# A change to a kernel

A Trainium2 kernel in Tile. Each change is traced through the code before it is run; then its result is given, and at the end why.

## The inputs

From the reference program:

~~~python
D_MODEL = 2048
BATCH = 1
SEQ = 512
DEPTH = 1
N_META = 16
BLOCK = 128
N_PAD = BLOCK - N_META
WINDOW = 128
ATT_HEADS = 16
ATT_KV_HEADS = 4
ATT_GROUP = ATT_HEADS // ATT_KV_HEADS
ATT_HEAD_DIM = D_MODEL // 32
ATT_WIDTH = ATT_HEADS * ATT_HEAD_DIM
ATT_KV_WIDTH = ATT_KV_HEADS * ATT_HEAD_DIM
ML_HEADS = 4
ML_V_DIM = D_MODEL // 8
ML_QK_DIM = ML_V_DIM // 2
ML_WIDTH = ML_HEADS * ML_V_DIM
ML_QK_WIDTH = ML_HEADS * ML_QK_DIM
CONV_WIDTH = 4
GATE_SOFTCAP = 15.0
IN_SIZES = (ATT_WIDTH, ATT_KV_WIDTH, ATT_KV_WIDTH,
            ML_QK_WIDTH, ML_QK_WIDTH, ML_WIDTH,
            ML_WIDTH, ML_HEADS, ML_HEADS)
IN_COLS = sum(IN_SIZES)
MIX_WIDTH = ATT_WIDTH + ML_WIDTH
D_FF = 4 * D_MODEL
N_BUCKETS = 32
MAX_DISTANCE = 128
EPS = 1e-6
NEG = -1e30
kernel_name = "hymba_swa_sink_mlstm_sqrelu"
_drawn_inputs = setup_inputs
def setup_inputs(seed: int = 0) -> dict:
    key = jax.random.key(seed)
    ks = jax.random.split(key, 16)
    f32 = jnp.float32
    nrm = lambda k, shape, s: jax.random.normal(k, shape, f32) * s
    return {
        "x": nrm(ks[0], (BATCH, SEQ, D_MODEL), 1.0),
        "meta_tokens": nrm(ks[1], (N_META, D_MODEL), 1.0),
        "w_in": nrm(ks[2], (DEPTH, D_MODEL, IN_COLS), D_MODEL ** -0.5),
        "conv_w": nrm(ks[3], (DEPTH, CONV_WIDTH, 2 * ML_QK_WIDTH), CONV_WIDTH ** -0.5),
        "conv_b": nrm(ks[4], (DEPTH, 2 * ML_QK_WIDTH), 0.01),
        "b_igate": nrm(ks[5], (DEPTH, ML_HEADS), 0.1),
        "b_fgate": jnp.linspace(3.0, 6.0, ML_HEADS, dtype=f32)[None] + nrm(ks[6], (DEPTH, ML_HEADS), 0.1),
        "attn_sinks": nrm(ks[7], (DEPTH, ATT_HEADS), 0.5),
        "rel_bias": nrm(ks[8], (N_BUCKETS, ATT_HEADS), 0.5),
        "mh_norm": 1.0 + nrm(ks[9], (DEPTH, ML_WIDTH), 0.02),
        "w_out": nrm(ks[10], (DEPTH, MIX_WIDTH, D_MODEL), MIX_WIDTH ** -0.5),
        "norm_mix": 1.0 + nrm(ks[11], (DEPTH, D_MODEL), 0.02),
        "norm_mlp": 1.0 + nrm(ks[12], (DEPTH, D_MODEL), 0.02),
        "w_up": nrm(ks[13], (DEPTH, D_MODEL, D_FF), D_MODEL ** -0.5),
        "w_down": nrm(ks[14], (DEPTH, D_FF, D_MODEL), D_FF ** -0.5),
        "norm_final": 1.0 + nrm(ks[15], (D_MODEL,), 0.02),
    }
def setup_inputs(seed=0):
    import zlib
    import numpy as np
    out = dict(_drawn_inputs(seed))
    spreads = {}
    factors = {'conv_b': 64.0,
     'b_igate': 25.133,
     'attn_sinks': 185.72,
     'mh_norm': 64.652,
     'norm_mix': 4.198,
     'norm_mlp': 10.885,
     'norm_final': 20.753}
    for name, (base, spread) in spreads.items():
        noise = np.random.default_rng([zlib.crc32(name.encode()), seed]).standard_normal(out[name].shape)
        drawn = base * np.exp(spread * noise) if base else spread * noise
        out[name] = __import__('jax').numpy.asarray(drawn.astype(out[name].dtype))
    for name, factor in factors.items():
        out[name] = (out[name] * factor).astype(out[name].dtype)
    return out
~~~

## The kernel

This version passes the check below. Parts that the changes do not touch are left out, as marked.

~~~python
import math
from contextlib import ExitStack
import numpy as np
import concourse.bass as bass
import concourse.tile as tile
from concourse import mybir
from concourse._compat import with_exitstack
F32 = mybir.dt.float32
F32R = mybir.dt.float32r
AF = mybir.ActivationFunctionType
ALU = mybir.AluOpType
PSUM = bass.MemoryType.PSUM
DRAM = bass.MemoryType.DRAM
P = 128
D = 2048
KT = D // P
SEQ = 512
NB = SEQ // P
META = 16
TOK = META + SEQ
HALF = TOK // 2
HEADS = 16
KV = 4
GRP = 4
HD = 64
MH = 4
MV = 256
FF = 8192
NBUCKET = 32
MAXDIST = 128
EPS = 1e-6
NEG = -1e30
NA0 = 4
WARM = 5
QB = 2
NQ = FF // P // 2
HTOK = SEQ // 2
NS_ = 3
MAN = {mybir.EngineType.PE}
ORDER = (0, 1, 3, 4, 6, 5, 2)
VL = 384
VM = 144
Q0, K0, V0, MQ0, MK0, MV0, MO0, G0 = 0, 1024, 1280, 1536, 2048, 2560, 3584, 4608
C_GMIX, C_GMLP, C_MH, C_CW, C_CB, C_SINK, C_GB, C_II = 0, 16, 32, 40, 72, 80, 96, 104
C_ID, C_TRI, C_MASK, C_ONE = 112, 240, 368, 496
C_N = 624
def q_columns():
    cols = []
    for ct in range(8):
        p, g = divmod(ct, GRP)
        for half in range(2):
            h = (2 * p + half) * GRP + g
            cols += list(range(h * HD, (h + 1) * HD))
    return np.array(cols)
def distance_onehot():
    exact = NBUCKET // 2
# ... lines 57 to 70 left out
def hybrid_layer(ctx, tc, io, out):
    nc = tc.nc
    pe, act, dve, pool, sync = nc.tensor, nc.scalar, nc.vector, nc.gpsimd, nc.sync
    cpool = ctx.enter_context(tc.tile_pool(name="cpool", bufs=1))
    wpool = ctx.enter_context(tc.tile_pool(name="wpool", bufs=3))
    xpool = ctx.enter_context(tc.tile_pool(name="xpool", bufs=1))
    gps = ctx.enter_context(tc.tile_pool(name="gps", bufs=4, space=PSUM))
    aps = ctx.enter_context(tc.tile_pool(name="aps", bufs=4, space=PSUM))
    dpool = ctx.enter_context(tc.tile_pool(name="dpool", bufs=1, space=DRAM))
    def bank(shape=(P, 512)):
        return gps.tile(list(shape), F32, tag="g", name="g")
    def abank(shape=(P, 512)):
        return aps.tile(list(shape), F32, tag="a", name="a")
    def xslot(i, shape):
        return xpool.tile(list(shape), F32R, tag=f"s{i}", name=f"s{i}")
    cst = cpool.tile([P, C_N], F32, name="cst")
# ... lines 87 to 94 left out
    mhalf = cpool.tile([P, 8], F32, name="mhalf")
    pool.memset(mhalf[:], -0.5)
    def split(dst_hi, dst_lo, src):
        act.copy(dst_hi, src)
        dve.tensor_tensor(out=dst_lo, in0=src, in1=dst_hi.bitcast(F32), op=ALU.subtract)
    def raw_tile():
        return wpool.tile([P, 2048], F32, tag="raw", name="raw", bufs=2)
    def hi_lo():
        hi = wpool.tile([P, 1024], F32R, tag="whi", name="whi")
        lo = wpool.tile([P, 1024], F32R, tag="wlo", name="wlo")
        return hi, lo
    def units(src):
        raw = raw_tile()
        sync.dma_start(out=raw[:], in_=src)
        for u in range(2):
            hi, lo = hi_lo()
            split(hi[:], lo[:], raw[:, u * 1024 : (u + 1) * 1024])
            yield hi, lo
    def rsqrt_mean(ssq, n, name, width, eps=None):
        v = cpool.tile([P, width], F32, name=name)
        if eps is None:
            pool.tensor_scalar(out=v[:], in0=ssq, scalar1=1.0 / n, scalar2=EPS, op0=ALU.mult, op1=ALU.add)
        else:
            pool.tensor_scalar(out=v[:], in0=ssq, scalar1=1.0 / n, scalar2=None, op0=ALU.mult)
            pool.tensor_tensor(out=v[:], in0=v[:], in1=eps, op=ALU.add)
        pool.tensor_tensor(out=v[:], in0=v[:], in1=mhalf[:, :width], op=ALU.pow)
        return v
    b1 = ExitStack()
    bpool = b1.enter_context(tc.tile_pool(name="bpool", bufs=1))
    qa = [bpool.tile([P, GRP, SEQ], F32, name=f"qa{p}") for p in range(2)]
    mq = bpool.tile([P, MH, SEQ], F32, name="mq")
    mk = bpool.tile([P, MH, TOK], F32, name="mk")
    rbc = bpool.tile([P, TOK], F32, name="rbc")
    xh, xl = [None] * KT, [None] * KT
    wtile = iter(range(64))
    def gemm_wide(bank=bank):
        ps = [bank((P, HALF)) for _ in range(2)]
        for u, (hi, lo) in enumerate(units(io["w1"][next(wtile)])):
# ... lines 133 to 142 left out
    def gemm_real():
        ps = bank()
        for u, (hi, lo) in enumerate(units(io["w1"][next(wtile)])):
            for j in range(8):
                kt = 8 * u + j
                wh, wl = hi[:, j * P : (j + 1) * P], lo[:, j * P : (j + 1) * P]
                xhr, xlr = xh[kt][:, META:], xl[kt][:, META:]
                pe.matmul(ps[:], wh, xhr, start=kt == 0, stop=False)
                pe.matmul(ps[:], wh, xlr, start=False, stop=False)
                pe.matmul(ps[:], wl, xhr, start=False, stop=kt == KT - 1)
        return ps
    groups = [(0, 1), (1, 1)] + [(k, 2) for k in range(2, KT, 2)]
    with tc.tile_pool(name="a0", bufs=1) as a0:
        ps0 = [bank() for _ in range(NA0)]
        warm = a0.tile([P, 256], F32, name="warm", tag="dg")
        dve.memset(warm[:], 0.0)
        act.copy(mhalf[:, :1], mhalf[:, 1:2])
        for _ in range(WARM):
            pe.matmul(ps0[0][:, :256], warm[:, :P], warm[:], start=True, stop=True)
        ssq = cpool.tile([P, NB + 1], F32, name="ssq")
        pool.memset(ssq[:], 1.0)
        def square_sums(b):
            n = P if b < NB else META
            xt = a0.tile([P, D], F32, name="xtok", bufs=2)
            sync.dma_start(out=xt[:n], in_=io["x"][b * P : (b + 1) * P] if b < NB else io["meta"])
            act.activation(xt[:n], xt[:n], AF.Square, accum_out=ssq[:n, b : b + 1])
        for k0, kn in groups:
            xr = a0.tile([P, kn, TOK], F32, name=f"xr{k0}")
# ... lines 171 to 201 left out
        dg = a0.tile([P, NB + 1, P], F32, name="dg", tag="dg")
# ... lines 203 to 211 left out
        rb = a0.tile([P, HEADS], F32, name="rb")
# ... lines 213 to 215 left out
        oh = a0.tile([P, VL + VM], F32, name="oh")
        sync.dma_start(out=oh[:], in_=io["oh"])
        vec = a0.tile([HEADS, VL + VM], F32, name="vec")
# ... lines 219 to 222 left out
        vdram = dpool.tile([HEADS, VL + VM], F32, name="vdram")
        sync.dma_start(out=vdram[:], in_=vec[:])
    def evac_q(ps, ct):
        p, g = divmod(ct, GRP)
        dve.scalar_tensor_tensor(
            out=qa[p][:, g], in0=ps[:], scalar=HD**-0.5, in1=rbc[:, META:], op0=ALU.mult, op1=ALU.mult
        )
    for ct in range(NA0):
        evac_q(ps0[ct], ct)
    def scale_rows(dst, ps):
        for s in range(2):
            sl = slice(s * HALF, (s + 1) * HALF)
            dve.tensor_tensor(out=dst[:, sl], in0=ps[s][:], in1=rbc[:, sl], op=ALU.mult)
    attn = ExitStack()
    apool = attn.enter_context(tc.tile_pool(name="apool", bufs=1, reuse_waits="tile"))
    vtok = apool.tile([P, NB, KV * HD], F32, name="vtok")
    vm = apool.tile([P, GRP, P], F32, name="vm")
    kz = {}
    def k_tile(p, ps):
        ks = apool.tile([P, TOK], F32, name="ks", tag="kv_t", bufs=1)
        scale_rows(ks, ps)
        for half in range(2):
            own, other = slice(half * HD, half * HD + HD), slice((1 - half) * HD, (1 - half) * HD + HD)
            zh, zl = (apool.tile([P, 832], F32R, name=f"kz{half}{i}") for i in range(2))
# ... lines 247 to 257 left out
    def v_tile(p):
        ps = gemm_wide()
        vs = apool.tile([P, TOK], F32, name="vs", tag="kv_t", bufs=1)
        vx = apool.tile([P, GRP, P], F32, name="vx", tag="pt", bufs=4)
# ... lines 262 to 276 left out
    def load_bias(p):
        b0 = apool.tile([P, 2 * GRP, 144], F32, name="b0")
        bb = apool.tile([P, 2 * GRP, 272], F32, name="bb")
        h0 = 2 * p * GRP
        W = VL + VM
        base = vdram[:]
        def win(off, pstep, n):
            return bass.AP(
                tensor=base.tensor, offset=base.offset + h0 * W + off,
                ap=[[pstep, P], [W, 2 * GRP], [1, n]],
            )
# ... lines 288 to 292 left out
    def attend(p, n):
# ... lines 294 to 297 left out
        pm = apool.tile([P, 2, GRP, META], F32, name="pm")
        m0 = 0 if n == 0 else 2 * P
        for half in range(2):
            kv = 2 * p + half
            pr = apool.tile([P, GRP, width], F32, name="pr", tag="pr", bufs=2)
            st = apool.tile([P, 5, GRP], F32, name="st", tag="st", bufs=4)
            mx, mn, es, den, rec = (st[:, i] for i in range(5))
            own, other = slice(half * HD, half * HD + HD), slice((1 - half) * HD, (1 - half) * HD + HD)
            qs = apool.tile([P, GRP, P], F32R, name="qs", tag="qs", bufs=QB)
# ... lines 307 to 339 left out
        for half in range(2):
# ... lines 341 to 343 left out
            own_t = apool.tile([P, GRP, P], F32, name="pt", tag="pt", bufs=4)
# ... lines 345 to 347 left out
            else:
                prev_t = apool.tile([P, GRP, P], F32, name="pt", tag="pt", bufs=4)
# ... lines 350 to 353 left out
                pts.append((own_t, prev_t))
        def keys(i, first, last):
            for half in range(2):
                c = (2 * p + half) * HD
                pe.matmul(
                    o[half * HD : half * HD + HD], vtok[:, n - i, c : c + HD],
                    pts[half][i][:].rearrange("p a b -> p (a b)"), start=first, stop=last,
                )
        def meta_keys(last):
            t = abank((P, P))
            pe.transpose(t[:], pm[:].rearrange("p a b c -> p (a b c)"), ident)
            pt = apool.tile([P, P], F32, name="pt", tag="pt", bufs=4)
            act.copy(pt[:], t[:])
            for g in range(GRP):
                pe.matmul(
                    o[:, g * P : (g + 1) * P], vm[:, g], pt[:], start=False, stop=last and g == GRP - 1
                )
# ... lines 371 to 375 left out
    def conv_tile(c):
        ps = gemm_wide()
        r = bpool.tile([P, TOK + 3], F32, name="cr", tag="cr", bufs=2)
        y = bpool.tile([P, TOK], F32, name="cy", tag="cy", bufs=1)
# ... lines 380 to 401 left out
    NS = NB + 1
    gt = {}
    def gate_tile():
        gr = bpool.tile([P, KT * 8], F32, name="gr")
        gw = bpool.tile([P, KT, 16], F32R, name="gw")
# ... lines 407 to 410 left out
        ps = [bank((P, HALF)) for _ in range(2)]
# ... lines 412 to 418 left out
        g16 = bpool.tile([16, TOK], F32, name="g16", tag="cy", bufs=1)
# ... lines 420 to 427 left out
        G = bpool.tile([P, NS, 8], F32, name="G")
# ... lines 429 to 436 left out
        def small(name):
            return bpool.tile([P, NS, MH], F32, name=name)
        li, lf, t1, t2, z, z2, acc = (small(f"gt{i}") for i in range(7))
# ... lines 440 to 463 left out
        b_, cb, wc, eb = (bpool.tile([P, NS * MH], F32, name=n) for n in ("gb_", "gcb", "gwc", "geb"))
# ... lines 465 to 471 left out
    def open_mlstm(mpool):
        ml["pool"] = mpool
        ml["v"] = mpool.tile([P, NB, MH, MV + 1], F32, name="mv1")
        ml["vm"] = mpool.tile([META, MH, MV + 1], F32, name="mvm")
        ml["C"] = mpool.tile([P, MH, MV + 1], F32, name="C")
        dve.memset(ml["v"][:, :, :, MV:], 1.0)
        dve.memset(ml["vm"][:, :, MV:], 1.0)
    def mv_tile(c):
        h, half = divmod(c, 2)
        ps = gemm_wide()
        vs = ml["pool"].tile([P, TOK], F32, name="mvs", bufs=1)
        scale_rows(vs, ps)
        t = abank((P, NB, P))
        for b in range(NB):
            pe.transpose(t[:, b], vs[:, META + b * P : META + (b + 1) * P], ident)
        act.copy(ml["v"][:, :, h, half * P : (half + 1) * P], t[:])
        t = abank((META, P))
        pe.transpose(t[:], vs[:, :META], ident)
        act.copy(ml["vm"][:, h, half * P : (half + 1) * P], t[:])
    def state_update(s):
# ... lines 492 to 496 left out
        kw = ml["pool"].tile([P, MH, P], F32, name="kw", bufs=1)
        v = ml["vm"] if s == 0 else ml["v"][:, s - 1]
        C = ml["C"]
# ... lines 500 to 512 left out
    def mlstm_block(n):
# ... lines 514 to 517 left out
        db = mp.tile([P, MH, P], F32, name="db", bufs=1)
# ... lines 519 to 525 left out
        e = mp.tile([P, MH, P], F32, name="e", bufs=1)
        qs = mp.tile([P, MH, P], F32, name="qs", bufs=1)
# ... lines 528 to 539 left out
        num = mp.tile([P, MH, MV + 1], F32, name="num", bufs=1)
        st = mp.tile([P, 3, MH], F32, name="mst", bufs=2)
        junk = mp.tile([P, MV], F32, name="mjunk", bufs=1)
# ... lines 543 to 574 left out
    def hm_raw(c):
        h, half = divmod(c, 2)
        return mk[:, h, META:] if half else mq[:, h]
    def mo_evac(c, ps):
        g = ml["pool"].tile([P, SEQ], F32, name=f"mo{c}")
        dve.tensor_tensor(out=g[:], in0=ps[:], in1=rbc[:, META:], op=ALU.mult)
        act.activation(g[:], g[:], AF.Sigmoid)
        return g
# ... lines 583 to 599 left out
    open_mlstm(mls.enter_context(tc.tile_pool(name="mpool", bufs=1, reuse_waits="tile")))
# ... lines 601 to 609 left out
    for kt in range(KT):
        ah[kt], al[kt] = xslot(2 * kt, (P, SEQ)), xslot(2 * kt + 1, (P, SEQ))
        if kt < 8:
            src = qa[kt // GRP][:, kt % GRP]
        else:
            c = kt - 8
            src = gates[c][:]
            dve.scalar_tensor_tensor(
                out=src, in0=hm_raw(c), scalar=mhn[:, c : c + 1], in1=src, op0=ALU.mult, op1=ALU.mult
            )
        split(ah[kt][:], al[kt][:], src)
    mls.close()
    b1.close()
    NJ = 4
    KQ = KT // 2
    hd = [[dpool.tile([P, 512], F32, name=f"hd{j}_{b}") for b in range(NB)] for j in range(NJ)]
    fdram = [dpool.tile([P, 4 * HTOK], F32, name=f"fd{i}") for i in range(NQ)]
    ssh = cpool.tile([P, NB, NJ], F32, name="ssh")
    def square_sum(junk, b, j, src):
        act.activation(junk, src, AF.Square, accum_out=ssh[:, b, j : j + 1])
    def tok_gemm(ps, stat, hi, lo, kts, first, last):
        for j, kt in enumerate(kts):
            wh, wl = hi[:, j * 512 : (j + 1) * 512], lo[:, j * 512 : (j + 1) * 512]
            for b in range(NB):
                a, c = stat(kt, b)
                pe.matmul(ps[b][:], a, wh, start=kt == first, stop=False)
                pe.matmul(ps[b][:], a, wl, start=False, stop=False)
                pe.matmul(ps[b][:], c, wh, start=False, stop=kt == last)
    def mix_stat(kt, b):
        t = slice(b * P, (b + 1) * P)
        return ah[kt][:, t], al[kt][:, t]
    b2s = ExitStack()
    b2 = b2s.enter_context(tc.tile_pool(name="b2", bufs=1, reuse_waits="tile"))
    yh, yl = {}, {}
    for p in ORDER:
        for j in range(2):
            yh[p, j] = b2.tile([P, 2, HTOK], F32R, name=f"yh{p}_{j}")
            yl[p, j] = b2.tile([P, 2, HTOK], F32R, name=f"yl{p}_{j}")
    def sum_tile():
        return b2.tile([P, 1024], F32, name="s", tag="s", bufs=NS_)
    def operand(src):
        w = hi_lo()
        split(w[0][:], w[1][:], src)
        return w
    def w_sum(dst, in0, in1, op):
        dve.tensor_tensor(out=dst[:], in0=in0, in1=in1, op=op)
    def up_quad(quad):
        raws = []
        for i in range(2):
            if quad % 2:
                raw = b2b.tile([P, 2048], F32, name=f"raw{i}")
            else:
                raw = raw_tile()
            sync.dma_start(out=raw[:], in_=io["w3"][quad, i])
            raws.append(raw)
        x11, x12 = raws[0][:, :1024], raws[0][:, 1024:]
        x22, x21 = raws[1][:, :1024], raws[1][:, 1024:]
        s1, s2, s3, s4 = (sum_tile() for _ in range(4))
        nb = abank if quad % 2 else bank
        pa, pb, pc = (nb((P, 2, HTOK)) for _ in range(3))
        pd = nb((P, HTOK))
        def product(p, w, out, q0=0, q1=KQ):
            for q in range(q0, q1):
                wh, wl = (t[:, q * P : (q + 1) * P] for t in w)
                ah_, al_ = yh[p, q // 2][:, q % 2], yl[p, q // 2][:, q % 2]
                pe.matmul(out, wh, ah_, start=q == 0, stop=False)
                pe.matmul(out, wh, al_, start=False, stop=False)
                pe.matmul(out, wl, ah_, start=False, stop=q == KQ - 1)
        pp2, pp6 = pa[:, 1], pd[:]
        if quad == 0:
            pp2, pp6 = pp6, pp2
            w_sum(s1, x21, x22, ALU.add)
            w_sum(s2, s1[:], x11, ALU.subtract)
            w_sum(s4, x12, s2[:], ALU.subtract)
            early = [(p, operand(src), o) for p, src, o in ((0, x11, pa[:, 0]), (1, x12, pp2), (2, s4[:], pc[:, 1]))]
            yield
            product(*early[0], 0, 2)
            yield
            for (p, w, o), q0 in zip(early, (2, 0, 0)):
                product(p, w, o, q0, KQ - 2)
            yield
            for p, w, o in early:
                product(p, w, o, KQ - 2, KQ)
            product(4, operand(s1[:]), pb[:, 1])
            product(3, operand(x22), pc[:, 0])
            w_sum(s3, x11, x21, ALU.subtract)
            product(6, operand(s3[:]), pb[:, 0])
            product(5, operand(s2[:]), pp6)
        else:
            product(0, operand(x11), pa[:, 0])
            product(1, operand(x12), pp2)
            product(3, operand(x22), pc[:, 0])
            w_sum(s1, x21, x22, ALU.add)
            w_sum(s2, s1[:], x11, ALU.subtract)
            product(4, operand(s1[:]), pb[:, 1])
            w_sum(s3, x11, x21, ALU.subtract)
            product(6, operand(s3[:]), pb[:, 0])
            w_sum(s4, x12, s2[:], ALU.subtract)
            product(5, operand(s2[:]), pp6)
            product(2, operand(s4[:]), pc[:, 1])
        d = b2b.tile([P, 4, HTOK], F32, name="d", bufs=2)
        sb = b2b.tile([P, HTOK], F32, name="sb")
        u2 = b2b.tile([P, 1, HTOK], F32, name="u2")
        u = b2b.tile([P, 2, HTOK], F32, name="u")
        act.copy(sb[:], pa[:, 0])
        dve.tensor_tensor(out=d[:, 0], in0=sb[:], in1=pp2, op=ALU.add)
        dve.tensor_tensor(out=u2[:, 0], in0=sb[:], in1=pp6, op=ALU.add)
        dve.tensor_tensor(out=u[:], in0=u2[:].to_broadcast([P, 2, HTOK]), in1=pb[:], op=ALU.add)
        dve.tensor_tensor(out=d[:, 3], in0=u[:, 0], in1=pb[:, 1], op=ALU.add)
        dve.tensor_tensor(out=d[:, 1:3], in0=u[:], in1=pc[:], op=ALU.add)
        flat = d[:].rearrange("p a b -> p (a b)")
        if quad < NQ - 1:
            act.activation(d[:], d[:], AF.Relu)
            act.activation(d[:], d[:], AF.Square)
            act.dma_start(out=fdram[quad][:], in_=flat)
        else:
            dve.scalar_tensor_tensor(out=d[:], in0=d[:], scalar=0.0, in1=d[:], op0=ALU.max, op1=ALU.mult)
            pool.dma_start(out=fdram[quad][:], in_=flat)
    first_quad = up_quad(0)
    with tc.tile_pool(name="b2a", bufs=1, reuse_waits="tile") as b2a:
        for j in range(NJ):
            cols = slice(j * 512, (j + 1) * 512)
            ps = [bank() for _ in range(NB)]
            hs = []
            for r in range(4):
                for u, (hi, lo) in enumerate(units(io["w2"][j, r])):
                    k0 = 4 * r + 2 * u
                    tok_gemm(ps, mix_stat, hi, lo, (k0, k0 + 1), 0, KT - 1)
                hs.append(b2a.tile([P, 512], F32, name=f"hs{r}", bufs=2))
                sync.dma_start(out=hs[r][:], in_=io["x"][r * P : (r + 1) * P, cols])
                if j > 0:
                    pool.tensor_scalar(
                        out=hs[r][:], in0=hs[r][:], scalar1=sc[:, r : r + 1], scalar2=1.0, op0=ALU.mult, op1=ALU.mult
                    )
            y = b2a.tile([P, 4, SEQ], F32, name="y")
            if j == 0:
# ... lines 746 to 753 left out
                epss = cpool.tile([P, NB], F32, name="epss")
# ... lines 755 to 765 left out
            def transposes(i, bs):
                for b in bs:
                    pe.transpose(ts[i][:, b], hs[b][:, i * P : (i + 1) * P], ident)
# ... lines 769 to 790 left out
            t1, t2, t4 = (b2a.tile([P, 2, HTOK], F32, name=f"t{i}")[:] for i in range(3))
# ... lines 792 to 804 left out
    ss2 = cpool.tile([P, NB], F32, name="ss2")
    dve.tensor_reduce(out=ss2[:], in_=ssh[:], op=ALU.add, axis=mybir.AxisListType.X)
    rstd2 = rsqrt_mean(ss2[:], D, "rstd2", NB, epss[:])
    r2 = cpool.tile([P, NB], F32, name="r2")
    pool.tensor_tensor(out=r2[:], in0=rstd2[:], in1=rstd2[:], op=ALU.mult)
    pool.tensor_tensor(out=r2[:], in0=r2[:], in1=sc[:], op=ALU.mult)
    with tc.tile_pool(name="b2b", bufs=1, reuse_waits="tile") as b2b:
        for _ in first_quad:
            pass
        for quad in range(1, NQ):
            for _ in up_quad(quad):
                pass
    b2s.close()
    NC = 8
    FK = FF // P // NC
    FQ = FK // 2
    PLAIN = (0, 1, 7, 3)
    SUMS = (2, 4, 5, 6)
    b3f = ctx.enter_context(tc.tile_pool(name="b3f", bufs=1, reuse_waits="tile"))
    b3r = ctx.enter_context(tc.tile_pool(name="b3r", bufs=1, reuse_waits="tile"))
    b3 = ctx.enter_context(tc.tile_pool(name="b3", bufs=1, reuse_waits="tile"))
    banks = iter(range(1 << 20))
    unit = {}
    xplain, xsums = (14, 15, 0, 1, 2, 3, 4, 5), range(6, 14)
    def gbank(shape=(P, 512)):
        return (bank, abank)[next(banks) // 4 % 2](shape)
    def f_unit(c, pair, f, src):
        shape = (P, 2, HTOK)
        i = 4 * pair + (PLAIN if f in PLAIN else SUMS).index(f)
        if f in PLAIN and c % 2:
            hi, lo = (b3r.tile(list(shape), F32R, name=f"r{i}_{n}") for n in range(2))
        else:
            slot = (xplain if f in PLAIN else xsums)[i]
            hi, lo = (xslot(2 * slot + n, shape) for n in range(2))
        unit[c, pair, f] = hi, lo
        split(hi[:], lo[:], src)
    frs = {}
    def f_load(c, pair):
        if c == pair == 0:
            fr = raw_tile()[:].rearrange("p (u a b) -> p u a b", u=2, a=4)
        else:
            fr = b3f.tile([P, 2, 4, HTOK], F32, name="fr", bufs=2)[:]
        frs[c, pair] = fr
        for u in range(2):
            (sync if c or pair == 0 else pool).dma_start(
                out=fr[:, u].rearrange("p a b -> p (a b)"), in_=fdram[c * FQ + 2 * pair + u][:]
            )
    def f_plain(c, pair):
        for f, i in zip(PLAIN, range(4)):
            f_unit(c, pair, f, frs[c, pair][:, :, i])
    def f_sums(c, pair):
        a11, a12, a21, a22 = (frs[c, pair][:, :, i] for i in range(4))
        s1, s2 = (b3.tile([P, 2, HTOK], F32, name=f"fs{i}")[:] for i in range(2))
        dve.tensor_tensor(out=s1, in0=a21, in1=a22, op=ALU.add)
        dve.tensor_tensor(out=s2, in0=s1, in1=a11, op=ALU.subtract)
        dve.tensor_tensor(out=a12, in0=a12, in1=s2, op=ALU.subtract)
        dve.tensor_tensor(out=a21, in0=a11, in1=a21, op=ALU.subtract)
        for f, src in ((2, a12), (4, s1), (5, s2), (6, a21)):
            f_unit(c, pair, f, src)
    raws_ = iter(range(1, 1 << 20))
    def raw3(src):
        raw = raw_tile() if next(raws_) % 3 < 2 else b3f.tile([P, 2048], F32, name="raw3")
        sync.dma_start(out=raw[:], in_=src)
        return raw
    def add_block(c, j, d):
        for b in range(NB):
            act.activation(d[:, b], d[:, b], AF.Copy, scale=r2[:, b : b + 1])
            pool.dma_start(out=hd[j][b][:], in_=d[:, b], accum_op=ALU.add)
    def f_stat(c, kt, b):
        t = slice(b % 2 * P, b % 2 * P + P)
        q = kt // 2
        hi, lo = unit[c, q // 2, ((0, 1), (7, 3))[b // 2][kt % 2]]
        return hi[:, q % 2, t], lo[:, q % 2, t]
    def down_classic(c, j, done):
        def stat(kt, b):
            return f_stat(c, kt, b)
        ps = [gbank() for _ in range(NB)]
        for r in range(2):
            raw = raw3(io["w4c"][c, j - 2, r])
            for u in range(2):
                hi, lo = operand(raw[:, u * 1024 : (u + 1) * 1024])
                k0 = 4 * r + 2 * u
                tok_gemm(ps, stat, hi, lo, (k0, k0 + 1), 0, FK - 1)
        done(c, j, ps)
    def classic_done(c, j, ps):
        d = b3.tile([P, NB, 512], F32, name="d", bufs=2)
        for b in range(NB):
            act.activation(d[:, b], ps[b][:], AF.Copy, scale=r2[:, b : b + 1])
            pool.dma_start(out=hd[j][b][:], in_=d[:, b], accum_op=ALU.add)
    def down_seven(c, j, done):
        raws = [raw3(io["w4w"][c, j, i]) for i in range(2)]
        y11, y21 = raws[0][:, :1024], raws[0][:, 1024:]
        y22, y12 = raws[1][:, :1024], raws[1][:, 1024:]
        t1, t2, t3, t4 = (b3.tile([P, 1024], F32, name="s", tag="s", bufs=NS_) for _ in range(4))
        ps = {}
        def product(p, w):
            ps[p] = gbank((P, 2, HTOK))
            wh, wl = w
            for t in range(2):
                for q in range(FQ):
                    hi, lo = unit[c, q // 2, p]
                    cols = slice(q * HTOK, (q + 1) * HTOK)
                    a, a2 = (x[:, q % 2, t * P : (t + 1) * P] for x in (hi, lo))
                    pe.matmul(ps[p][:, t], a, wh[:, cols], start=q == 0, stop=False)
                    pe.matmul(ps[p][:, t], a, wl[:, cols], start=False, stop=False)
                    pe.matmul(ps[p][:, t], a2, wh[:, cols], start=False, stop=q == FQ - 1)
        product(0, operand(y11))
        product(1, operand(y21))
        product(2, operand(y22))
        w_sum(t1, y12, y11, ALU.subtract)
        w_sum(t2, y22, t1[:], ALU.subtract)
        product(4, operand(t1[:]))
        w_sum(t3, y22, y12, ALU.subtract)
        product(5, operand(t2[:]))
        w_sum(t4, y21, t2[:], ALU.subtract)
        product(6, operand(t3[:]))
        product(3, operand(t4[:]))
        d = b3.tile([P, NB, 512], F32, name="d", bufs=2)
        sb = b3.tile([P, 2, HTOK], F32, name="sb")
        u0, u1 = (b3.tile([P, 2, HTOK], F32, name=f"u{i}") for i in range(2))
        act.copy(sb[:], ps[0][:])
        def c_out(row, col):
            return d[:, 2 * row : 2 * row + 2, col * HTOK : (col + 1) * HTOK]
        dve.tensor_tensor(out=c_out(0, 0), in0=sb[:], in1=ps[1][:], op=ALU.add)
        dve.tensor_tensor(out=u1[:], in0=sb[:], in1=ps[5][:], op=ALU.add)
        dve.tensor_tensor(out=u0[:], in0=u1[:], in1=ps[6][:], op=ALU.add)
        dve.tensor_tensor(out=u1[:], in0=u1[:], in1=ps[4][:], op=ALU.add)
        dve.tensor_tensor(out=c_out(0, 1), in0=u1[:], in1=ps[2][:], op=ALU.add)
        dve.tensor_tensor(out=c_out(1, 1), in0=u0[:], in1=ps[4][:], op=ALU.add)
        dve.tensor_tensor(out=c_out(1, 0), in0=u0[:], in1=ps[3][:], op=ALU.add)
        done(c, j, d)
    def prepare(c, part):
        for pair in range(2):
            if part == f_plain:
                f_load(c, pair)
            part(c, pair)
    prepare(0, f_plain)
    for c in range(NC - 1):
        if c == 0:
            down_classic(c, 3, classic_done)
            prepare(c, f_sums)
        down_seven(c, 0, add_block)
        down_seven(c, 1, add_block)
        prepare(c + 1, f_plain)
        if c == 0:
            down_classic(c, 2, classic_done)
        else:
            down_seven(c, 2, add_block)
            down_classic(c, 3, classic_done)
        prepare(c + 1, f_sums)
    c = NC - 1
    h1 = [[None] * NJ for _ in range(NB)]
    nf = b3f.tile([P, 2, 4, HTOK], F32, name="fr", bufs=2)[:].rearrange("p a b c -> p (a b c)")
    junk = b3.tile([P, 512], F32, name="junk")
    sync.dma_start(out=nf, in_=io["nf"])
    def load_h1(j):
        for b in range(NB):
            slot = xplain[2 * b + j // 2]
            h1[b][j] = xpool.tile([P, 512], F32, tag=f"s{2 * slot + j % 2}", name=f"h{b}_{j}")
            sync.dma_start(out=h1[b][j][:], in_=hd[j][b][:])
    def add_mlp(src, b, j):
        h = h1[b][j][:]
        dve.scalar_tensor_tensor(out=h, in0=src, scalar=r2[:, b : b + 1], in1=h, op0=ALU.mult, op1=ALU.add)
        square_sum(junk[:], b, j, h)
    def last_done(c, j, blk):
        load_h1(j)
        for b in range(NB):
            add_mlp(blk[b][:] if j == 2 else blk[:, b], b, j)
            dve.tensor_tensor(out=h1[b][j][:], in0=h1[b][j][:], in1=nf[:, j * 512 : (j + 1) * 512], op=ALU.mult)
    down_seven(c, 0, last_done)
    down_seven(c, 1, last_done)
    down_classic(c, 2, last_done)
    load_h1(3)
    wh, wl = [], []
    for r in range(2):
        raw = raw3(io["w4c"][c, 1, r])
        for j in range(4):
            kt = 4 * r + j
            wh.append(xslot(2 * xsums[kt], (P, 512)))
            wl.append(xslot(2 * xsums[kt] + 1, (P, 512)))
            split(wh[kt][:], wl[kt][:], raw[:, j * 512 : (j + 1) * 512])
    for b in range(NB):
        ps = gbank()
        tok = slice(b * P, (b + 1) * P)
        for kt in range(FK):
            a, a2 = f_stat(c, kt, b)
            pe.matmul(ps[:], a, wh[kt][:], start=kt == 0, stop=False)
            pe.matmul(ps[:], a, wl[kt][:], start=False, stop=False)
            pe.matmul(ps[:], a2, wh[kt][:], start=False, stop=kt == FK - 1)
        add_mlp(ps[:], b, 3)
        s1 = b3.tile([P, 1], F32, name=f"s1_{b}")
        dve.tensor_reduce(out=s1[:], in_=ssh[:, b], op=ALU.add, axis=mybir.AxisListType.X)
# ... lines 997 to 1009 left out
def layouts(inputs):
# ... lines 1011 to 1015 left out
    cols = q_columns()
    def kslab(w):
        return w.reshape(KT, P, -1).transpose(1, 0, 2)
# ... lines 1019 to 1024 left out
    tiles += [w_in[:, MO0 + i * P : MO0 + (i + 1) * P] for i in range(8)]
    w1 = np.stack([kslab(t).reshape(P, 2048) for t in tiles])
    wg = kslab(w_in[:, G0 : G0 + 8]).reshape(P, KT * 8)
    w_out = a["w_out"][0]
    w_out = np.concatenate([w_out[cols], w_out[1024:]], axis=0)
    w2 = w_out.reshape(4, 4, P, 4, 512).transpose(3, 0, 2, 1, 4).reshape(4, 4, P, 2048)
    w3 = a["w_up"][0].reshape(4, 2, 2, P, NQ, 2, P)
    w3 = [[w3[:, kh, :, :, :, i].transpose(3, 2, 0, 1, 4).reshape(NQ, P, 1024) for kh in range(2)] for i in range(2)]
    w3 = np.stack(
        [np.concatenate([w3[0][0], w3[0][1]], axis=2), np.concatenate([w3[1][1], w3[1][0]], axis=2)], axis=1
    )
    w4 = a["w_down"][0].reshape(8, 2, 4, P, 4, 512).transpose(0, 4, 1, 3, 2, 5).reshape(8, 4, 2, P, 2048)
    w4c = w4[:, 2:]
    w4q = a["w_down"][0].reshape(8, 4, 2, P, 4, 2, 256)[:, :, :, :, :3]
    w4q = w4q.transpose(0, 4, 2, 5, 3, 1, 6).reshape(8, 3, 2, 2, P, 1024)
    w4w = np.stack(
        [np.concatenate([w4q[:, :, 0, 0], w4q[:, :, 1, 0]], axis=3), np.concatenate([w4q[:, :, 1, 1], w4q[:, :, 0, 1]], axis=3)],
        axis=2,
    )
    cst = np.zeros((P, C_N), f32)
    s = np.arange(P)
    cst[:, C_ID : C_ID + P] = np.eye(P, dtype=f32)
    causal = s[:, None] <= s[None, :]
    cst[:, C_TRI : C_TRI + P] = causal
    cst[:, C_MASK : C_MASK + P] = np.where(causal, f32(0.0), f32(NEG))
    cst[:, C_ONE : C_ONE + P] = 1.0
    cst[:16, C_II : C_II + 8] = np.concatenate([np.eye(8, dtype=f32)] * 2)
    cst[:, C_GMIX : C_GMIX + KT] = a["norm_mix"][0].reshape(KT, P).T
    cst[:, C_GMLP : C_GMLP + KT] = a["norm_mlp"][0].reshape(KT, P).T
    cst[:, C_MH : C_MH + 8] = a["mh_norm"][0].reshape(8, P).T
    cst[:, C_CW : C_CW + 32] = a["conv_w"][0].reshape(4, 8, P).transpose(2, 1, 0).reshape(P, 32)
    cst[:, C_CB : C_CB + 8] = a["conv_b"][0].reshape(8, P).T
    cst[:, C_SINK : C_SINK + HEADS] = a["attn_sinks"][0][None]
    cst[:, C_GB : C_GB + 4] = a["b_igate"][0][None]
    cst[:, C_GB + 4 : C_GB + 8] = a["b_fgate"][0][None]
    nf = np.broadcast_to(a["norm_final"][None], (P, D))
# ... lines 1061 to 1065 left out
def kernel(**inputs):
# ... lines 1067 to 1069 left out
    arrays, io = {}, {}
    for name, v in layouts(inputs).items():
        arrays[f"in_{name}_dram"] = v
        io[name] = nc.dram_tensor(
            f"in_{name}_dram", v.shape, mybir.dt.from_np(v.dtype), kind="ExternalInput"
        ).ap()
    out = nc.dram_tensor("out_0_dram", (SEQ, D), F32, kind="ExternalOutput").ap()
# ... lines 1077 to 1081 left out
~~~

## The check

Each version is built for the chip and then run in the instruction-level simulator with its race detector on. The run must end, and the outputs must be finite and agree with the reference within bounds. A version can fail by a data race, a semaphore race, a deadlock, NaN or inf, wrong values, a read of memory that it has not written, or a refusal by the build. The simulator fills memory that was never written with NaN and refuses most reads of bytes that still belong to an earlier tile. Tile gives a tile its slot at its first write; tiles of one tag take their slots in the order in which the code first writes them, while other ready work may be reordered; a deadlock over slots is found when the kernel is built.

## Change 1, to the kernel above

~~~diff
--- before.py
+++ after.py
@@ -37,7 +37,7 @@
 HTOK = SEQ // 2
 NS_ = 3
 MAN = {mybir.EngineType.PE}
-ORDER = (0, 1, 3, 4, 6, 5, 2)
+ORDER = (0, 1, 5, 4, 6, 2, 3)
 VL = 384
 VM = 144
 Q0, K0, V0, MQ0, MK0, MV0, MO0, G0 = 0, 1024, 1280, 1536, 2048, 2560, 3584, 4608
@@ -623,7 +623,8 @@
     NJ = 4
     KQ = KT // 2
     hd = [[dpool.tile([P, 512], F32, name=f"hd{j}_{b}") for b in range(NB)] for j in range(NJ)]
-    fdram = [dpool.tile([P, 4 * HTOK], F32, name=f"fd{i}") for i in range(NQ)]
+    NC = 8
+    fdram = [[dpool.tile([P, 4, 2, HTOK], F32, name=f"fd{i}_{n}") for n in range(2)] for i in range(NQ // 2)]
     ssh = cpool.tile([P, NB, NJ], F32, name="ssh")
     def square_sum(junk, b, j, src):
         act.activation(junk, src, AF.Square, accum_out=ssh[:, b, j : j + 1])
@@ -666,18 +667,17 @@
         x22, x21 = raws[1][:, :1024], raws[1][:, 1024:]
         s1, s2, s3, s4 = (sum_tile() for _ in range(4))
         nb = abank if quad % 2 else bank
-        pa, pb, pc = (nb((P, 2, HTOK)) for _ in range(3))
-        pd = nb((P, HTOK))
-        def product(p, w, out, q0=0, q1=KQ):
+        def product(p, w, out, q0=0, q1=KQ, start=True):
             for q in range(q0, q1):
                 wh, wl = (t[:, q * P : (q + 1) * P] for t in w)
                 ah_, al_ = yh[p, q // 2][:, q % 2], yl[p, q // 2][:, q % 2]
-                pe.matmul(out, wh, ah_, start=q == 0, stop=False)
-                pe.matmul(out, wh, al_, start=False, stop=False)
-                pe.matmul(out, wl, ah_, start=False, stop=q == KQ - 1)
-        pp2, pp6 = pa[:, 1], pd[:]
+                pe.matmul(out, wh, ah_, start=start and q == 0, stop=False, skip_group_check=True)
+                pe.matmul(out, wh, al_, start=False, stop=False, skip_group_check=True)
+                pe.matmul(out, wl, ah_, start=False, stop=q == KQ - 1, skip_group_check=True)
         if quad == 0:
-            pp2, pp6 = pp6, pp2
+            pa, pb, pc = (nb((P, 2, HTOK)) for _ in range(3))
+            pd = nb((P, HTOK))
+            pp2, pp6 = pd[:], pa[:, 1]
             w_sum(s1, x21, x22, ALU.add)
             w_sum(s2, s1[:], x11, ALU.subtract)
             w_sum(s4, x12, s2[:], ALU.subtract)
@@ -695,36 +695,49 @@
             w_sum(s3, x11, x21, ALU.subtract)
             product(6, operand(s3[:]), pb[:, 0])
             product(5, operand(s2[:]), pp6)
+            d = b2b.tile([P, 4, HTOK], F32, name="d", bufs=2)
+            v = b2b.tile([P, 4, HTOK], F32, name="fs")
+            sb, u2, u = v[:, 2], v[:, 3], v[:, :2]
+            act.copy(sb, pa[:, 0])
+            dve.tensor_tensor(out=d[:, 0], in0=sb, in1=pp2, op=ALU.add)
+            dve.tensor_tensor(out=u2, in0=sb, in1=pp6, op=ALU.add)
+            dve.tensor_tensor(out=u, in0=v[:, 3:].to_broadcast([P, 2, HTOK]), in1=pb[:], op=ALU.add)
+            dve.tensor_tensor(out=d[:, 3], in0=u[:, 0], in1=pb[:, 1], op=ALU.add)
+            dve.tensor_tensor(out=d[:, 1:3], in0=u, in1=pc[:], op=ALU.add)
+            act.activation(d[:], d[:], AF.Relu)
         else:
-            product(0, operand(x11), pa[:, 0])
-            product(1, operand(x12), pp2)
-            product(3, operand(x22), pc[:, 0])
+            X, B = nb((P, HTOK)), nb((P, 2, HTOK))
+            W, Q = B[:, 0], B[:, 1]
+            d = b2b.tile([P, 4, HTOK], F32, name="d", bufs=2)
+            product(0, operand(x11), X[:])
+            act.copy(d[:, 0], X[:])
             w_sum(s1, x21, x22, ALU.add)
             w_sum(s2, s1[:], x11, ALU.subtract)
-            product(4, operand(s1[:]), pb[:, 1])
+            product(1, operand(x12), W)
+            product(5, operand(s2[:]), X[:], start=False)
+            dve.tensor_tensor(out=d[:, 0], in0=d[:, 0], in1=W, op=ALU.add)
+            act.copy(d[:, 2], X[:])
+            product(4, operand(s1[:]), Q)
             w_sum(s3, x11, x21, ALU.subtract)
-            product(6, operand(s3[:]), pb[:, 0])
+            act.copy(d[:, 1], Q)
+            product(6, operand(s3[:]), X[:], start=False)
             w_sum(s4, x12, s2[:], ALU.subtract)
-            product(5, operand(s2[:]), pp6)
-            product(2, operand(s4[:]), pc[:, 1])
-        d = b2b.tile([P, 4, HTOK], F32, name="d", bufs=2)
-        sb = b2b.tile([P, HTOK], F32, name="sb")
-        u2 = b2b.tile([P, 1, HTOK], F32, name="u2")
-        u = b2b.tile([P, 2, HTOK], F32, name="u")
-        act.copy(sb[:], pa[:, 0])
-        dve.tensor_tensor(out=d[:, 0], in0=sb[:], in1=pp2, op=ALU.add)
-        dve.tensor_tensor(out=u2[:, 0], in0=sb[:], in1=pp6, op=ALU.add)
-        dve.tensor_tensor(out=u[:], in0=u2[:].to_broadcast([P, 2, HTOK]), in1=pb[:], op=ALU.add)
-        dve.tensor_tensor(out=d[:, 3], in0=u[:, 0], in1=pb[:, 1], op=ALU.add)
-        dve.tensor_tensor(out=d[:, 1:3], in0=u[:], in1=pc[:], op=ALU.add)
-        flat = d[:].rearrange("p a b -> p (a b)")
-        if quad < NQ - 1:
-            act.activation(d[:], d[:], AF.Relu)
-            act.activation(d[:], d[:], AF.Square)
-            act.dma_start(out=fdram[quad][:], in_=flat)
-        else:
-            dve.scalar_tensor_tensor(out=d[:], in0=d[:], scalar=0.0, in1=d[:], op0=ALU.max, op1=ALU.mult)
-            pool.dma_start(out=fdram[quad][:], in_=flat)
+            act.copy(d[:, 3], X[:])
+            product(2, operand(s4[:]), Q, start=False)
+            dve.tensor_tensor(out=d[:, 3], in0=d[:, 3], in1=d[:, 1], op=ALU.add)
+            act.activation(d[:, 0], d[:, 0], AF.Relu)
+            product(3, operand(x22), X[:], start=False)
+            dve.tensor_tensor(out=d[:, 2], in0=d[:, 2], in1=Q, op=ALU.add)
+            act.activation(d[:, 2:4], d[:, 2:4], AF.Relu)
+            act.activation(d[:, 1], X[:], AF.Relu)
+        act.activation(d[:], d[:], AF.Square)
+        fs = b2b.tile([P, 4, HTOK], F32, name="fs")
+        dve.tensor_tensor(out=fs[:, 0], in0=d[:, 2], in1=d[:, 3], op=ALU.add)
+        dve.tensor_tensor(out=fs[:, 1], in0=fs[:, 0], in1=d[:, 0], op=ALU.subtract)
+        dve.tensor_tensor(out=fs[:, 2], in0=d[:, 2], in1=d[:, 0], op=ALU.subtract)
+        dve.tensor_tensor(out=fs[:, 3], in0=d[:, 1], in1=fs[:, 1], op=ALU.subtract)
+        act.dma_start(out=fdram[quad // 2][0][:, :, quad % 2], in_=d[:])
+        act.dma_start(out=fdram[quad // 2][1][:, :, quad % 2], in_=fs[:])
     first_quad = up_quad(0)
     with tc.tile_pool(name="b2a", bufs=1, reuse_waits="tile") as b2a:
         for j in range(NJ):
@@ -815,9 +828,9 @@
             for _ in up_quad(quad):
                 pass
     b2s.close()
-    NC = 8
     FK = FF // P // NC
     FQ = FK // 2
+    FPOS = (0, 1, 7, 3, 4, 5, 6, 2)
     PLAIN = (0, 1, 7, 3)
     SUMS = (2, 4, 5, 6)
     b3f = ctx.enter_context(tc.tile_pool(name="b3f", bufs=1, reuse_waits="tile"))
@@ -828,42 +841,26 @@
     xplain, xsums = (14, 15, 0, 1, 2, 3, 4, 5), range(6, 14)
     def gbank(shape=(P, 512)):
         return (bank, abank)[next(banks) // 4 % 2](shape)
-    def f_unit(c, pair, f, src):
+    def f_unit(c, pair, f):
         shape = (P, 2, HTOK)
         i = 4 * pair + (PLAIN if f in PLAIN else SUMS).index(f)
-        if f in PLAIN and c % 2:
+        if f in PLAIN and f != 7 and c % 2:
             hi, lo = (b3r.tile(list(shape), F32R, name=f"r{i}_{n}") for n in range(2))
         else:
             slot = (xplain if f in PLAIN else xsums)[i]
             hi, lo = (xslot(2 * slot + n, shape) for n in range(2))
         unit[c, pair, f] = hi, lo
-        split(hi[:], lo[:], src)
-    frs = {}
-    def f_load(c, pair):
-        if c == pair == 0:
-            fr = raw_tile()[:].rearrange("p (u a b) -> p u a b", u=2, a=4)
-        else:
-            fr = b3f.tile([P, 2, 4, HTOK], F32, name="fr", bufs=2)[:]
-        frs[c, pair] = fr
-        for u in range(2):
-            (sync if c or pair == 0 else pool).dma_start(
-                out=fr[:, u].rearrange("p a b -> p (a b)"), in_=fdram[c * FQ + 2 * pair + u][:]
-            )
-    def f_plain(c, pair):
-        for f, i in zip(PLAIN, range(4)):
-            f_unit(c, pair, f, frs[c, pair][:, :, i])
-    def f_sums(c, pair):
-        a11, a12, a21, a22 = (frs[c, pair][:, :, i] for i in range(4))
-        s1, s2 = (b3.tile([P, 2, HTOK], F32, name=f"fs{i}")[:] for i in range(2))
-        dve.tensor_tensor(out=s1, in0=a21, in1=a22, op=ALU.add)
-        dve.tensor_tensor(out=s2, in0=s1, in1=a11, op=ALU.subtract)
-        dve.tensor_tensor(out=a12, in0=a12, in1=s2, op=ALU.subtract)
-        dve.tensor_tensor(out=a21, in0=a11, in1=a21, op=ALU.subtract)
-        for f, src in ((2, a12), (4, s1), (5, s2), (6, a21)):
-            f_unit(c, pair, f, src)
+        pos = FPOS.index(f)
+        fu = b3f.tile([P, 2, HTOK], F32, name="fu", bufs=5)
+        sync.dma_start(out=fu[:], in_=fdram[2 * c + pair][pos // 4][:, pos % 4])
+        split(hi[:], lo[:], fu[:])
+    def prepare(c, fs):
+        for f in fs:
+            for pair in range(2):
+                f_unit(c, pair, f)
     raws_ = iter(range(1, 1 << 20))
     def raw3(src):
-        raw = raw_tile() if next(raws_) % 3 < 2 else b3f.tile([P, 2048], F32, name="raw3")
+        raw = raw_tile() if next(raws_) % 4 < 2 else b3f.tile([P, 2048], F32, name="raw3", bufs=2)
         sync.dma_start(out=raw[:], in_=src)
         return raw
     def add_block(c, j, d):
@@ -880,7 +877,7 @@
             return f_stat(c, kt, b)
         ps = [gbank() for _ in range(NB)]
         for r in range(2):
-            raw = raw3(io["w4c"][c, j - 2, r])
+            raw = raw3(io["w4c"][0, r])
             for u in range(2):
                 hi, lo = operand(raw[:, u * 1024 : (u + 1) * 1024])
                 k0 = 4 * r + 2 * u
@@ -893,68 +890,58 @@
             pool.dma_start(out=hd[j][b][:], in_=d[:, b], accum_op=ALU.add)
     def down_seven(c, j, done):
         raws = [raw3(io["w4w"][c, j, i]) for i in range(2)]
-        y11, y21 = raws[0][:, :1024], raws[0][:, 1024:]
-        y22, y12 = raws[1][:, :1024], raws[1][:, 1024:]
+        y11, y12 = raws[0][:, :1024], raws[0][:, 1024:]
+        y21, y22 = raws[1][:, :1024], raws[1][:, 1024:]
         t1, t2, t3, t4 = (b3.tile([P, 1024], F32, name="s", tag="s", bufs=NS_) for _ in range(4))
-        ps = {}
-        def product(p, w):
-            ps[p] = gbank((P, 2, HTOK))
+        X, W, Q = bank((P, 2, HTOK)), abank((P, 2, HTOK)), abank((P, 2, HTOK))
+        d = b3.tile([P, NB, 512], F32, name="d", bufs=2)
+        def product(p, w, out, start=True):
             wh, wl = w
             for t in range(2):
                 for q in range(FQ):
                     hi, lo = unit[c, q // 2, p]
                     cols = slice(q * HTOK, (q + 1) * HTOK)
                     a, a2 = (x[:, q % 2, t * P : (t + 1) * P] for x in (hi, lo))
-                    pe.matmul(ps[p][:, t], a, wh[:, cols], start=q == 0, stop=False)
-                    pe.matmul(ps[p][:, t], a, wl[:, cols], start=False, stop=False)
-                    pe.matmul(ps[p][:, t], a2, wh[:, cols], start=False, stop=q == FQ - 1)
-        product(0, operand(y11))
-        product(1, operand(y21))
-        product(2, operand(y22))
+                    last = t == 1 and q == FQ - 1
+                    pe.matmul(out[:, t], a, wh[:, cols], start=start and t == q == 0, stop=False, skip_group_check=True)
+                    pe.matmul(out[:, t], a, wl[:, cols], start=False, stop=False, skip_group_check=True)
+                    pe.matmul(out[:, t], a2, wh[:, cols], start=False, stop=last, skip_group_check=True)
+        def c_out(row, col):
+            return d[:, 2 * row : 2 * row + 2, col * HTOK : (col + 1) * HTOK]
+        product(0, operand(y11), X)
+        act.copy(c_out(0, 0), X[:])
         w_sum(t1, y12, y11, ALU.subtract)
         w_sum(t2, y22, t1[:], ALU.subtract)
-        product(4, operand(t1[:]))
-        w_sum(t3, y22, y12, ALU.subtract)
-        product(5, operand(t2[:]))
+        product(1, operand(y21), W)
+        product(5, operand(t2[:]), X, start=False)
+        dve.tensor_tensor(out=c_out(0, 0), in0=c_out(0, 0), in1=W[:], op=ALU.add)
+        act.copy(c_out(0, 1), X[:])
+        w_sum(t3, y12, y22, ALU.subtract)
+        product(4, operand(t1[:]), Q)
+        act.copy(c_out(1, 0), Q[:])
         w_sum(t4, y21, t2[:], ALU.subtract)
-        product(6, operand(t3[:]))
-        product(3, operand(t4[:]))
-        d = b3.tile([P, NB, 512], F32, name="d", bufs=2)
-        sb = b3.tile([P, 2, HTOK], F32, name="sb")
-        u0, u1 = (b3.tile([P, 2, HTOK], F32, name=f"u{i}") for i in range(2))
-        act.copy(sb[:], ps[0][:])
-        def c_out(row, col):
-            return d[:, 2 * row : 2 * row + 2, col * HTOK : (col + 1) * HTOK]
-        dve.tensor_tensor(out=c_out(0, 0), in0=sb[:], in1=ps[1][:], op=ALU.add)
-        dve.tensor_tensor(out=u1[:], in0=sb[:], in1=ps[5][:], op=ALU.add)
-        dve.tensor_tensor(out=u0[:], in0=u1[:], in1=ps[6][:], op=ALU.add)
-        dve.tensor_tensor(out=u1[:], in0=u1[:], in1=ps[4][:], op=ALU.add)
-        dve.tensor_tensor(out=c_out(0, 1), in0=u1[:], in1=ps[2][:], op=ALU.add)
-        dve.tensor_tensor(out=c_out(1, 1), in0=u0[:], in1=ps[4][:], op=ALU.add)
-        dve.tensor_tensor(out=c_out(1, 0), in0=u0[:], in1=ps[3][:], op=ALU.add)
+        product(6, operand(t3[:]), X, start=False)
+        act.copy(c_out(1, 1), X[:])
+        product(2, operand(y22), Q, start=False)
+        dve.tensor_tensor(out=c_out(1, 1), in0=c_out(1, 1), in1=c_out(1, 0), op=ALU.add)
+        product(3, operand(t4[:]), X, start=False)
+        dve.tensor_tensor(out=c_out(0, 1), in0=c_out(0, 1), in1=Q[:], op=ALU.add)
+        act.copy(c_out(1, 0), X[:])
         done(c, j, d)
-    def prepare(c, part):
-        for pair in range(2):
-            if part == f_plain:
-                f_load(c, pair)
-            part(c, pair)
-    prepare(0, f_plain)
+    prepare(0, PLAIN)
+    down_classic(0, 3, classic_done)
+    prepare(0, (5, 4, 6, 2))
     for c in range(NC - 1):
-        if c == 0:
-            down_classic(c, 3, classic_done)
-            prepare(c, f_sums)
-        down_seven(c, 0, add_block)
-        down_seven(c, 1, add_block)
-        prepare(c + 1, f_plain)
-        if c == 0:
-            down_classic(c, 2, classic_done)
-        else:
-            down_seven(c, 2, add_block)
-            down_classic(c, 3, classic_done)
-        prepare(c + 1, f_sums)
+        for j in range(3 if c == 0 else 4):
+            down_seven(c, j, add_block)
+            if j == 1:
+                prepare(c + 1, (0, 1, 3))
+        prepare(c + 1, (5, 4, 6, 2))
+        if c == NC - 2:
+            prepare(c + 1, (7,))
     c = NC - 1
     h1 = [[None] * NJ for _ in range(NB)]
-    nf = b3f.tile([P, 2, 4, HTOK], F32, name="fr", bufs=2)[:].rearrange("p a b c -> p (a b c)")
+    nf = b3f.tile([P, D], F32, name="nf")[:]
     junk = b3.tile([P, 512], F32, name="junk")
     sync.dma_start(out=nf, in_=io["nf"])
     def load_h1(j):
@@ -969,15 +956,15 @@
     def last_done(c, j, blk):
         load_h1(j)
         for b in range(NB):
-            add_mlp(blk[b][:] if j == 2 else blk[:, b], b, j)
+            add_mlp(blk[:, b], b, j)
             dve.tensor_tensor(out=h1[b][j][:], in0=h1[b][j][:], in1=nf[:, j * 512 : (j + 1) * 512], op=ALU.mult)
     down_seven(c, 0, last_done)
     down_seven(c, 1, last_done)
-    down_classic(c, 2, last_done)
+    down_seven(c, 2, last_done)
     load_h1(3)
     wh, wl = [], []
     for r in range(2):
-        raw = raw3(io["w4c"][c, 1, r])
+        raw = raw3(io["w4c"][1, r])
         for j in range(4):
             kt = 4 * r + j
             wh.append(xslot(2 * xsums[kt], (P, 512)))
@@ -1034,12 +1021,11 @@
         [np.concatenate([w3[0][0], w3[0][1]], axis=2), np.concatenate([w3[1][1], w3[1][0]], axis=2)], axis=1
     )
     w4 = a["w_down"][0].reshape(8, 2, 4, P, 4, 512).transpose(0, 4, 1, 3, 2, 5).reshape(8, 4, 2, P, 2048)
-    w4c = w4[:, 2:]
-    w4q = a["w_down"][0].reshape(8, 4, 2, P, 4, 2, 256)[:, :, :, :, :3]
-    w4q = w4q.transpose(0, 4, 2, 5, 3, 1, 6).reshape(8, 3, 2, 2, P, 1024)
+    w4c = w4[[0, 7], 3]
+    w4q = a["w_down"][0].reshape(8, 4, 2, P, 4, 2, 256)
+    w4q = w4q.transpose(0, 4, 2, 5, 3, 1, 6).reshape(8, 4, 2, 2, P, 1024)
     w4w = np.stack(
-        [np.concatenate([w4q[:, :, 0, 0], w4q[:, :, 1, 0]], axis=3), np.concatenate([w4q[:, :, 1, 1], w4q[:, :, 0, 1]], axis=3)],
-        axis=2,
+        [np.concatenate([w4q[:, :, i, 0], w4q[:, :, i, 1]], axis=3) for i in range(2)], axis=2
     )
     cst = np.zeros((P, C_N), f32)
     s = np.arange(P)
~~~

### Trace

1. Hunks in order.
- `ORDER` permutes the allocation of the `yh`/`yl` tiles in `b2`.
- `fdram` becomes 16 pairs of DRAM tiles `[P, 4, 2, HTOK]`.
- `product` in `up_quad` gains `start` and `skip_group_check`.
- Quad 0 keeps `pa, pb, pc, pd` and stages through one tile of tag `fs`.
- The other quads use two banks, `X` and `B` (halves `W`, `Q`).
- All quads now also write the four sums `fs` to DRAM.
- `f_unit` loads its own `fu` (5 buffers) and sends f = 7 always to `xslot`; `raw3` gets 2 buffers.
- `down_seven` accumulates in three banks `X, W, Q`, with outputs staged in `d`.
- The schedule uses `down_seven` for j = 3 when c is 1..6, prepares f = 7 only for c = 0 and c = 7, and gives `nf` its own tile.
- The tail uses `down_seven(c, 2, last_done)` and `w4c[1, r]`; `w4c`/`w4w` layouts are rebuilt.

2. Does the new `up_quad` algebra match? The old results are d0 = p0+p1, d1 = p0+p5+p6+p3, d2 = p0+p5+p4+p2, d3 = p0+p5+p6+p4. In the new code X holds p0, then p0+p5 (copied to d2), then p0+p5+p6 (copied to d3), then that plus p3 (Relu into d1). Q holds p4 (copied to d1), then p4+p2. `d[:, 3]` adds `d[:, 1]` = p4 before d1 is overwritten, and `d[:, 2]` adds Q = p4+p2. All four agree.

3. Do the written bits survive in `B`? It is 2*256 fp32 = 2048 bytes, one bank. Product 1 starts on W. Product 4 starts on Q and clears the whole bank's bits, but not W's data (the Trainium skill's PSUM page says `first_mm` clears bits only), and W receives no later matmul. Product 2 uses `start=False` on Q, whose bits product 4 set, so it adds. X is alone in its bank, and ScalarE reads do not change bits. The reads of W against the writes of Q are different engines on one bank, which Tile serializes within a tile. Quad 0 finishes product 0 on `pa[:, 0]` before product 5 starts `pa[:, 1]`; products 2 then 3 on `pc`, and 4 then 6 on `pb`, are likewise sequential.

4. Is tag `fs` safe in quad 0? `v` (4 KiB) writes slice 2, slice 3, then slices 0 and 1. Its last reader is the add into `d[:, 1:3]`, and the later `fs` tile is written only after that in code order. The broadcast input `v[:, 3:]` does not overlap the output `v[:, :2]`. This use holds.

5. DRAM indices. Quad 31 writes `fdram[15][n][:, :, 1]`; c = 7, pair = 1 reads `fdram[15]`. The old index was 4c+2*pair+u; divided by two it gives 2c+pair, with remainder u. `FPOS` places 0, 1, 7, 3 at d0..d3 = a11, a12, a21, a22, as before. Sums: `fs0` = a21+a22 (f = 4), `fs1` = `fs0`-a11 (f = 5), `fs3` = a12-`fs1` (f = 2). `fs2` = a21-a11 is the negative of the old operand for f = 6, and `t3` changes to y12-y22, also negated, so product 6 is unchanged. Both halves are written for every position before the reads.

6. `down_seven`. `start=start and t == q == 0` clears the bank once; at t = 1, q = 0 the bits of `out[:, 1]` are clear, so the first matmul overwrites. Outputs: (0,0) = p0+p1; (0,1) = p0+p5 plus Q = p4+p2; (1,1) = p0+p5+p6 plus p4, staged in (1,0); (1,0) = p0+p5+p6+p3. These equal the old sums. `w4w` now carries y11|y12 and y21|y22, matching the new slices. `w4[[0, 7], 3]` has shape (2, 2, P, 2048), matching `io["w4c"][0, r]` and `[1, r]`.

7. Space at the end: `b3f` goes from 24 KiB to 10+16+8 = 34 KiB; `b3r` loses 4 tiles of 2 KiB; `b3` loses `fs0`, `fs1`, `sb`, `u0`, `u1`, 10 KiB. The net is 8 KiB less.

8. Slots of the units in middle trips. For c = 0, f = 0, 1, 7, 3 take `xplain` positions 0..3 and 4..7. At c = 1, j = 1, units 0, 1, 3 of c = 2 enter `xslot`; c = 0's readers have already been issued. At c = 2, the units of c = 3 enter `b3r`, last read by c = 1. Sums for c+1 follow the last `down_seven` of c. These trips release each predecessor before its successor.

9. Last trip: where does f = 7 of c = 7 live? The condition `f in PLAIN and f != 7 and c % 2` is false for 7, so i = 4*pair+2. Pair 0 gives `xplain[2]` = 0, tags `s0`, `s1`; pair 1 gives `xplain[6]` = 4, tags `s8`, `s9`. `prepare(c + 1, (7,))` at c = 6 writes them. Their only readers go through `f_stat(7, kt, b)` with b = 2, 3 and even kt, in the final token loop, because `down_seven` names only products 0..6.

10. Who else takes those tags before that loop? `load_h1` uses `slot = xplain[2 * b + j // 2]` and tag `s{2 * slot + j % 2}`. At j = 0, b = 1: `xplain[2]` = 0, tag `s0`. At j = 0, b = 3: `s8`. At j = 1: `s1` and `s9`. `xpool` has `bufs=1`. Before the change, c = 7's plain units were all in `b3r`, leaving these tags free. Now the DMA writing `h1[1][0]` must wait for unit (7, 0, 7) hi to be released, hence for the final loop's matmuls of b = 2, 3.

11. Can the final loop run first by reordering? `last_done(7, 0)` reads `blk[:, 1]`, the `d` tile of `down_seven(7, 0)`, in `add_mlp` with `in1=h`, so that tile stays live until `h1[1][0]` is loaded. Tag `d` has 2 buffers: j = 0 takes one, j = 1 the other, held in the same way through `h1[1][1]` on `s1`, and j = 2 needs one of the two. Its first write is `act.copy(c_out(0, 0), X[:])`, so that copy waits for `s0` or `s1`. Product 5 of j = 2 writes X, which the copy reads, so product 5 waits too.

12. Does the final loop need product 5? `wh[kt]` takes `xslot(2 * xsums[kt])`. f = 5 has SUMS index 2, so `wh[2]` takes tag `s16` (`xsums[2]` = 8), held by unit (7, 0, 5), which product 5 of j = 2 still has to read. The final matmuls of kt = 2 therefore wait for `wh[2]`, which waits for product 5. The release of unit (7, 0, 7) needs all its readers, the b = 2 and b = 3 matmuls at kt = 0 and 2, and each b's kt = 2 matmul needs `wh[2]`. The ring closes: `h1[1][0]` → unit 7's readers → `wh[2]` → product 5 → copy into the third `d` → first `d` → `add_mlp` → `h1[1][0]`. No ordering of ready work escapes it.

13. Remaining places: `nf` has its own tag and is loaded before use. The unseen closing lines cannot release unit 7 earlier, since its readers are printed. The interleaving of quad 0 in the left-out part of the j loop is not visible.

14. Weighing: the arithmetic, PSUM bits and indices hold. The slot cycle on `s0` (and `s1`, `s8`, `s9`) is independent of schedule and is found when the kernel is built, before any value exists. The forecast is a deadlock over slots.

Verdict before the run: it deadlocks (chance of passing: 4 in 100).

### Result

The version deadlocked.

~~~text
DeadlockException: Deadlock detected!
Tile h1_0_21028 (needed by I-21029, InstDMACopy from kernel.py::951) is waiting for a slot of tag 's0' of pool 'xpool' (bufs=1); all of that tag's slots are held by s0_20791.
Tile h1_1_21268 (needed by I-21269, InstDMACopy from kernel.py::951) is waiting for a slot of tag 's1' of pool 'xpool' (bufs=1); all of that tag's slots are held by s1_20792.
Tile h3_0_21032 (needed by I-21033, InstDMACopy from kernel.py::951) is waiting for a slot of tag 's8' of pool 'xpool' (bufs=1); all of that tag's slots are held by s8_20797.
Tile h3_1_21272 (needed by I-21273, InstDMACopy from kernel.py::951) is waiting for a slot of tag 's9' of pool 'xpool' (bufs=1); all of that tag's slots are held by s9_20798.
Tile s12_21536 (needed by I-21538, InstTensorCopy from kernel.py::98) is waiting for a slot of tag 's12' (without tag= or offset=, a tile's tag is its name) of pool 'xpool' (bufs=1); all of that tag's slots are held by s12_20779.
Tile s16_21544 (needed by I-21546, InstTensorCopy from kernel.py::98) is waiting for a slot of tag 's16' (without tag= or offset=, a tile's tag is its name) of pool 'xpool' (bufs=1); all of that tag's slots are held by s16_20743.
Tile s18_21548 (needed by I-21550, InstTensorCopy from kernel.py::98) is waiting for a slot of tag 's18' (without tag= or offset=, a tile's tag is its name) of pool 'xpool' (bufs=1); all of that tag's slots are held by s18_20767.
Tile s20_21554 (needed by I-21556, InstTensorCopy from kernel.py::98) is waiting for a slot of tag 's20' (without tag= or offset=, a tile's tag is its name) of pool 'xpool' (bufs=1); all of that tag's slots are held by s20_20785.
Tile s24_21562 (needed by I-21564, InstTensorCopy from kernel.py::98) is waiting for a slot of tag 's24' (without tag= or offset=, a tile's tag is its name) of pool 'xpool' (bufs=1); all of that tag's slots are held by s24_20749.
[cut]
~~~

## Trying a fix

Steps 9 to 12 found this fault: `h1_0`, `h1_1`, `h3_0`, `h3_1` wait for `s0`, `s1`, `s8`, `s9`, held by the f = 7 units of c = 7. Those four need other slots; the finished `fu` tag has five of equal size, costing no space. The message is cut.

~~~diff
--- before.py
+++ after.py
@@ -948,5 +948,8 @@
         for b in range(NB):
             slot = xplain[2 * b + j // 2]
-            h1[b][j] = xpool.tile([P, 512], F32, tag=f"s{2 * slot + j % 2}", name=f"h{b}_{j}")
+            if b % 2 and j < 2:
+                h1[b][j] = b3f.tile([P, 512], F32, tag="fu", name=f"h{b}_{j}", bufs=5)
+            else:
+                h1[b][j] = xpool.tile([P, 512], F32, tag=f"s{2 * slot + j % 2}", name=f"h{b}_{j}")
             sync.dma_start(out=h1[b][j][:], in_=hd[j][b][:])
     def add_mlp(src, b, j):
~~~

The last `fu` tile is split before `load_h1(0)`, so all five slots come free without the final loop. Four stay with `h1`, and no later printed line asks for one. The first `d` can then be released, product 5 runs, and `wh[2]` gets its slot. Both shapes take 2 KiB per partition, so the total is unchanged. The left-out closing lines and any race hidden by the failed build remain the risk; a pass is likely. Chance of passing: 85 in 100.

The patched version passed the check.

The patched version passed, so the four `h1` tiles fit in tag `fu` and no second fault shows; it was not run on a chip. The patch cures the fault and keeps every part of the change. It gives up a little freedom: those four loads now wait for the splits of earlier `fu` tiles. Giving the f = 7 units of c = 7 slots outside `xpool` is another place to mend, at 8 KiB. The left-out closing lines stay unread.

## Why change 1 failed

The deciding rule stands under "The check": a tile takes its slot at its first write, so with one buffer per tag the previous holder must first be released by all its readers. Before the change the condition `f in PLAIN and c % 2` kept every plain unit of c = 7 in `b3r`, so `load_h1` found the `xplain` tags free of tiles that the final loop still had to read.

On a chip. The build stops while the instructions are being ordered, so no program exists and nothing reaches a chip.

The trace in hindsight. Steps 9 to 12 decided the case, and they hold. The link through the third `d` tile in step 11 is not in the printed part of the message and rests on the code; the pass of the patched version, which changes only where four `h1` tiles live, agrees with it. That version keeps the algebra, written-bit use, DRAM indices and layouts of steps 2 to 6, so its pass settles those for the check. Step 13 left the interleaving of quad 0 open because of left-out lines; the pass settles that for the check as well.

To carry over. When a change moves a tile into a shared tag, list its last reader and every later claimant of its slot. If a claimant is first written before that reader in the code, follow what the reader needs, including operand slots and output tiles, for a path back to the claimant.
